# A change to a kernel

A Trainium2 kernel in Tile. Each change is traced through the code before it is run; then its result is given, and at the end why.

## The inputs

From the reference program:

~~~python
D_MODEL = 1024
BATCH = 1
SEQ = 512
DEPTH = 1
CHUNK = 64
QBLK = 128
EPS = 1e-6
REC_HEADS = 4
REC_DK = 128
REC_DV = 128
REC_W = REC_HEADS * REC_DV
ATT_HEADS = 8
ATT_DH = 64
ATT_W = ATT_HEADS * ATT_DH
IDX_HEADS = 8
IDX_DIM = 64
TOPK_MAX = 256
NUM_BUCKETS = 32
MAX_DISTANCE = 128
N_GROUPS = 4
EXPERTS_PER_GROUP = 4
N_EXPERTS = N_GROUPS * EXPERTS_PER_GROUP
TOP_K_EXPERTS = 2
D_EXPERT = 512
MIX_W = REC_W + ATT_W
IN_SIZES = (REC_HEADS * REC_DK,
            REC_HEADS * REC_DK,
            REC_W,
            REC_W,
            ATT_W, ATT_W, ATT_W,
            IDX_HEADS * IDX_DIM,
            IDX_DIM,
            IDX_HEADS)
D_IN = int(sum(IN_SIZES))
IN_OFFSETS = tuple(int(o) for o in np.cumsum(IN_SIZES)[:-1])
kernel_name = 'hymba_hgrn2_dsa_hmoe_block'
_drawn_inputs = setup_inputs
def setup_inputs(seed: int = 0) -> dict:
    key = jax.random.key(seed)
    ks = jax.random.split(key, 24)
    f32 = jnp.float32
    def nrm(k, shape, s):
        return jax.random.normal(k, shape, f32) * s
    D = D_MODEL
    return {
        'x': nrm(ks[0], (BATCH, SEQ, D), 1.0),
        'c': nrm(ks[1], (BATCH, D), 1.0),
        'w_ada': nrm(ks[2], (DEPTH, D, 6 * D), 0.5 * D ** -0.5),
        'b_ada': nrm(ks[3], (DEPTH, 6 * D), 0.02),
        'norm1_g': 1.0 + nrm(ks[4], (DEPTH, D), 0.02),
        'norm2_g': 1.0 + nrm(ks[5], (DEPTH, D), 0.02),
        'w_in': nrm(ks[6], (DEPTH, D, D_IN), D ** -0.5),
        'lb_logits': nrm(ks[7], (DEPTH + 1, REC_HEADS * REC_DK), 0.5),
        'rec_out_g': 1.0 + nrm(ks[8], (DEPTH, REC_W), 0.02),
        'q_norm_g': 1.0 + nrm(ks[9], (DEPTH, ATT_DH), 0.02),
        'k_norm_g': 1.0 + nrm(ks[10], (DEPTH, ATT_DH), 0.02),
        'idx_k_norm_g': 1.0 + nrm(ks[11], (DEPTH, IDX_DIM), 0.02),
        'idx_k_norm_b': nrm(ks[12], (DEPTH, IDX_DIM), 0.02),
        'attn_out_g': 1.0 + nrm(ks[13], (DEPTH, ATT_W), 0.02),
        'rel_bias': nrm(ks[14], (NUM_BUCKETS, ATT_HEADS), 0.5),
        'w_out': nrm(ks[15], (DEPTH, MIX_W, D), MIX_W ** -0.5),
        'w_rg': nrm(ks[16], (DEPTH, D, N_GROUPS), D ** -0.5),
        'b_rg': nrm(ks[17], (DEPTH, N_GROUPS), 0.01),
        'w_re': nrm(ks[18], (DEPTH, D, N_EXPERTS), D ** -0.5),
        'b_re': nrm(ks[19], (DEPTH, N_EXPERTS), 0.01),
        'w1': nrm(ks[20], (DEPTH, N_EXPERTS, D, D_EXPERT), D ** -0.5),
        'w3': nrm(ks[21], (DEPTH, N_EXPERTS, D, D_EXPERT), D ** -0.5),
        'w2': nrm(ks[22], (DEPTH, N_EXPERTS, D_EXPERT, D), D_EXPERT ** -0.5),
    }
def setup_inputs(seed=0):
    import zlib
    import numpy as np
    out = dict(_drawn_inputs(seed))
    spreads = {}
    factors = {'norm1_g': 3.739,
     'norm2_g': 5.973,
     'lb_logits': 6.725,
     'rec_out_g': 8.0,
     'q_norm_g': 8.0,
     'k_norm_g': 8.0,
     'idx_k_norm_g': 5.014,
     'idx_k_norm_b': 5.299,
     'attn_out_g': 8.0,
     'b_rg': 8.0,
     'b_re': 8.0}
    for name, (base, spread) in spreads.items():
        noise = np.random.default_rng([zlib.crc32(name.encode()), seed]).standard_normal(out[name].shape)
        drawn = base * np.exp(spread * noise) if base else spread * noise
        out[name] = __import__('jax').numpy.asarray(drawn.astype(out[name].dtype))
    for name, factor in factors.items():
        out[name] = (out[name] * factor).astype(out[name].dtype)
    return out
~~~

## The kernel

This version passes the check below. Parts that the changes do not touch are left out, as marked.

~~~python
from contextlib import ExitStack
import numpy as np
import concourse.bass as bass
import concourse.tile as tile
from concourse import mybir
from concourse._compat import with_exitstack
F32 = mybir.dt.float32
F32R = mybir.dt.float32r
BF16 = mybir.dt.bfloat16
I32 = mybir.dt.int32
U32 = mybir.dt.uint32
AF = mybir.ActivationFunctionType
OP = mybir.AluOpType
# ... lines 14 to 16 left out
T, D, P = 512, 1024, 128
KT = D // P
# ... lines 19 to 22 left out
WPB = 3
WX = 1
RING = 4
DDB = 6
MWB = 5
EWB = 8
TMP = {"nl": 3, "pt": 4, "sq": 2, "zs": 2}
TMP2 = {"nl": 2, "oh": 3, "sq": 2, "zs": 2}
TAIL = "f0 s0 g0 r0 f1 s1 g1 r1 f2 s2 g2 r2 k0 q0 v0 f3 s3 g3 r3 k1 q1 v1 k2 q2 v2 k3 q3 v3"
CROSS = 200
SAME = 120
WINDOW = 100
RANKS = "split -2 use -2 iq -1 topk 4 unit 1 att 1 hgrn 3 level 4 rows 3 ada 5 load 5 out 6 pz 7 post 0 first 3 norm -3 hx -1"
ADA_LEAD = 3
LATE = 1000
# ... lines 38 to 44 stand in the diff
POST_D = 1,
EITHER_D, EITHER_P = 1100, 2400
LOADS1 = 28
LOADS2 = 34
IK_PIECE, IQ0, RF0, RQ0, RI0, RG0, AQ0, AK0, AV0 = 0, 1, 5, 9, 13, 17, 21, 25, 29
RANK = {_a: int(_b) for _a, _b in zip(RANKS.split()[::2], RANKS.split()[1::2])}
CST = {}
_off = 0
for _n, _w in (("ident", 128), ("tok", 4), ("tokT", 4), ("tri", 128), ("slot", 128), ("bo64", 128), ("sel2", 128), ("hmask", 448)):
    CST[_n] = (_off, _off + _w)
    _off += _w
CST_W, CST_N = CST["tokT"][1], _off
# ... lines 57 to 63 stand in the diff
class Desk:
    def __init__(self):
        self.free = dict.fromkeys(("pe", "act", "dve", "pool", "dma", "port"), 1700.0)
        self.at, self.last = 0.0, None
        self.tasks, self.done, self.taken, self.count = [], {}, {}, 0
    def engine(self, eng, name):
        return Engine(self, eng, name)
    def issue(self, name, cost, port=False):
        start = max(self.free[name], self.at + (CROSS if self.last != name else 0 if name == "pe" else SAME))
        if port:
            start = max(start, self.free["port"])
        self.free[name] = self.at = start + cost
        if port:
            self.free["port"] = self.at
        self.last = name
    def move(self, size=1.0):
        t = self.free["dma"] = max(self.free["dma"], self.at) + 1460 * size
        return t + LATE
    def spawn(self, gen, name, rank):
        self.count += 1
        self.tasks.append(Task(gen, name, RANK[rank], self.at, self.last, self.count))
    def mark(self, name):
        self.done[name] = self.at
    def start(self, s):
        w, t = s.wait, s.ready
        if isinstance(w, tuple):
# ... lines 90 to 93 left out
            return max(t, self.done[kind, i]) if (kind, i) in self.done else None
        if isinstance(w, list):
            for n in w:
                if n not in self.done:
                    return None
                t = max(t, self.done[n])
# ... lines 100 to 107 left out
    def run(self, *names):
        while self.tasks if not names else not all(n in self.done for n in names):
# ... lines 110 to 119 left out
    def step(self, s, t):
        if not isinstance(s.wait, (str, dict)):
            s.ready = t
        self.at, self.last = s.ready, s.last
        try:
            s.wait = s.gen.send(s.pick)
            s.ready, s.last = self.at, self.last
# ... lines 127 to 137 left out
class Engine:
    RATE = {"act": 0.84, "dve": 1.04, "pool": 2.3}
    def __init__(self, desk, eng, name):
        self.desk, self.eng, self.name = desk, eng, name
    def __getattr__(self, op):
# ... lines 143 to 145 left out
        def call(*a, **k):
# ... lines 147 to 154 left out
            if self.name == "pe":
# ... lines 156 to 158 left out
                elif w.dtype == BF16:
                    cost = max(0.4167 * n, 28.0)
                elif o.shape[0] == 32:
# ... lines 162 to 168 left out
                if op in ("max", "activation") or op.startswith("reduce"):
                    n = int(np.prod(a[1].shape[1:])) + 100 * ("accum_out" in k)
                if op.startswith("tensor_scalar") or op in ("memset", "tensor_copy"):
                    src = a[1] if op != "memset" else None
                    if self.name == "pool" or src is None or getattr(src, "space", None) != PSUM:
                        rate *= 0.52
                cost = 60 + n * rate
            self.desk.issue(self.name, cost, port)
# ... lines 177 to 183 stand in the diff
    sp = nc.sync
    act, dve, pool, pe = (desk.engine(e, n) for e, n in (
        (nc.scalar, "act"), (nc.vector, "dve"), (nc.gpsimd, "pool"), (nc.tensor, "pe")))
    ctx.enter_context(tc.manual_schedule())
    cp = ctx.enter_context(tc.tile_pool(name="cp", bufs=1))
    dp = ctx.enter_context(tc.tile_pool(name="dp", bufs=1, space=DRAM))
    wp = ctx.enter_context(tc.tile_pool(name="wp", bufs=WPB))
    ar = ctx.enter_context(tc.tile_pool(name="ar", bufs=1))
    mp = ctx.enter_context(tc.tile_pool(name="mp", bufs=1))
    mixer = ctx.enter_context(ExitStack())
# ... lines 194 to 196 left out
    def ring(name="raw"):
        return ar.tile([P, D], F32, tag="raw", name=name, bufs=RING)
    def bank(shape=None, tag="a"):
        return ps.tile(shape or [P, 512], F32, tag=tag, name=tag, bufs=BANKS[tag])
    def slot_bank(shape=None, tag="a"):
        yield tag, BANKS[tag]
        return bank(shape, tag), desk.take(tag)
    def slot_banks(shape=None, tag="a"):
        while True:
            yield tag, BANKS[tag]
            yield tag, BANKS[tag] - 1
            i = desk.taken.get(tag, 0) - BANKS[tag]
            if i < 0 or (tag, i) in desk.done:
                return [(bank(shape, tag), desk.take(tag)) for _ in range(2)]
# ... lines 211 to 213 left out
    def slot_tmp(tag, name, shape=None, dtype=F32):
        yield tag, area[0][1][tag]
        return tmp(tag, name, shape, dtype), desk.take(tag)
    def slot_work(name, bufs, shape=None):
        yield name, bufs
        return work(name, shape, bufs), desk.take(name)
# ... lines 220 to 222 left out
    act.dma_start(vc, vec)
    act.dma_start(cs, cst[:, 0:CST_W])
# ... lines 225 to 230 left out
    def V(n, j=None):
        a, b = VEC[n]
        return vc[:, a:b] if j is None else vc[:, a + j:a + j + 1]
    ident = C("ident")
    eps = cp.tile([P, 1], F32, name="eps")
    dve.memset(eps, EPS)
    ones = cp.tile([P, P], F32, name="ones")
    dve.memset(ones, 1.0)
# ... lines 239 to 241 left out
    modD = dp.tile([8, 512], F32, name="modD")
# ... lines 243 to 247 left out
    def tmp(tag, name, shape=None, dtype=F32):
        own, bufs = area[0]
        return own.tile(shape or [P, T], dtype, tag=tag, name=name, bufs=bufs[tag])
# ... lines 251 to 253 left out
    pair = [None] * KT
    fresh = lambda kt, name, dtype=F32: place4(f"B{kt}", [P, 2, T], dtype, name)
    def set_mix(kt, v):
        yield "act"
        pair[kt] = fresh(kt, "mix", F32R)
        act.copy(pair[kt][:, 0], v)
        eng = yield from either(0.5)
        eng.tensor_tensor(pair[kt][:, 1], v, pair[kt][:, 0].bitcast(F32), op=OP.subtract)
        mark(("mix", kt))
    cT = cp.tile([P, 8], F32, name="cT")
    act.activation(cT, V("c"), AF.Exp, scale=-1.0)
    dve.tensor_scalar(cT, cT, 1.0, None, op0=OP.add)
    dve.reciprocal(cT, cT)
    dve.tensor_tensor(cT, cT, V("c"), op=OP.mult)
    order = [IK_PIECE] + [IQ0 + j for j in range(4)]
    for s in TAIL.split():
        order.append({"k": AK0, "q": AQ0, "v": AV0, "r": RI0, "f": RF0, "s": RQ0, "g": RG0}[s[0]] + int(s[1]))
    NZ = len(order)
    stream = [w_in[i] for i in order] + [w_out[i] for i in range(8)]
    raws, halves = {}, {}
    def fetch(n):
        if n < len(stream):
            raws[n] = ring()
            sp.dma_start(raws[n], stream[n])
# ... lines 278 to 297 stand in the diff
            halves[n] = wh, wl
            mark(("split", n))
            fetch(n + RING)
    g1b = mp.tile([P, D], F32, tag="g1b", name="g1b")
    hx = [None] * KT
    hp = ExitStack()
    hd = hp.enter_context(tc.tile_pool(name="hd", bufs=1))
    cB = hd.tile([P, 8, 32], F32, name="cB")
    dve.tensor_copy(cB, cT[:, :, None].to_broadcast([P, 8, 32]))
    sel4 = hd.tile([P, 1], F32, name="sel4")
    dve.reduce_sum(sel4, ident[:, 0:P:32], axis=AX)
    sc1 = hd.tile([P, KT], F32, name="sc1")
    dve.tensor_scalar(sc1, V("sc1b"), 1.0, None, op0=OP.add)
    gs1 = hd.tile([P, KT], F32, name="gs1")
    sh1 = hd.tile([P, KT], F32, name="sh1")
    xt, chunk = [], {}
    for i in range(4):
        xt.append(hd.tile([P, 2, T], F32, name="xt", bufs=4))
        sp.dma_start(xt[i].rearrange("p a b -> p (a b)"), xT[i])
        desk.done["xt", i] = desk.move()
# ... lines 318 to 321 left out
    def chunk_gen():
        for k in range(KT):
            yield [("chunk", k - 3)] * (k > 2)
            chunk[k] = hd.tile([P, KT, 2 * P], F32, name="chunk", bufs=3)
            sp.dma_start(chunk[k].rearrange("p a b -> p (a b)"), w_ada1[k])
            desk.done["ada1", k] = desk.move(2.0)
            if k < RING:
                fetch(k)
            if k == RING:
                sp.dma_start(relb, rel)
                sp.dma_start(t5s, t5)
                sp.dma_start(ts.rearrange("p a b -> p (a b)"), cst[:, CST["tri"][0]:CST["slot"][1]])
                desk.done["line0"] = desk.move(0.3)
    def square_gen():
        acc = hd.tile([P, T], F32, name="accx")
        for i in range(4):
# ... lines 338 to 342 left out
            for j in range(2):
                if i + j:
                    dve.tensor_tensor(acc, sq[:, 0] if i == 0 else acc, sq[:, j], op=OP.add)
        ms, mb = yield from slot_bank()
        yield "pe"
        pe.matmul(ms, ones, acc, start=True, stop=True)
# ... lines 349 to 352 left out
    def norm1_gen():
        for k in range(KT):
            yield [("ada1", k)]
            bk, mb = yield from slot_bank()
            for j in range(KT):
                yield "pe"
                g = j % 4
                pe.matmul(bk[32 * g:32 * g + 32, 0:256], cB[:, j], chunk[k][:, j], start=j < 4, stop=j > 3)
# ... lines 361 to 363 left out
            act.copy(row.rearrange("p a b -> p (a b)"), bk[:, 0:256])
            yield "pe"
            for i in range(2):
                pe.matmul(bk[:, 256 + i:257 + i], row[:, i], sel4, start=True, stop=True)
            yield "dve"
            dve.tensor_scalar(gs1[:, k:k + 1], bk[:, 256:257], sc1[:, k:k + 1], V("n1g", k), op0=OP.add, op1=OP.mult)
            dve.tensor_scalar(sh1[:, k:k + 1], bk[:, 257:258], V("sh1b", k), None, op0=OP.add)
            mark(mb)
            spawn(hx_gen(k), ("hx", k), "hx")
    def hx_gen(k):
# ... lines 374 to 381 left out
        dve.scalar_tensor_tensor(hx[k][:, 1], v, sh1[:, k:k + 1], hx[k][:, 0].bitcast(F32), op0=OP.add,
                                 op1=OP.subtract)
    def line_gen():
# ... lines 385 to 388 left out
        pool.tensor_scalar_mul(own0, ident, -float(T))
        pool.tensor_tensor(own0, own0, trib, op=OP.add)
        line = hd.tile([8, 640], F32, name="line")
        for c0, c1 in ((0, 512), (512, 640)):
            pl, mb = yield from slot_bank()
# ... lines 394 to 399 left out
    def mm3(o, ah, al, bh, bl, start, stop):
        pe.matmul(o, ah, bh, start=start, stop=False)
        pe.matmul(o, ah, bl, start=False, stop=False)
        pe.matmul(o, al, bh, start=False, stop=stop)
    def mm3_halves(outs, a, ca, b, cb, stop):
        for sa, sb in ((0, 0), (0, 1), (1, 0)):
            for i, o in enumerate(outs):
                r = slice(64 * i, 64 * i + 64)
                pe.matmul(o, a[r, sa, ca], b[r, sb, cb], start=sa + sb == 0, stop=stop and sa == 1)
    def z_gen(ns, tag):
        for n in ns:
            i = order[n]
            yield [("split", n)]
            z, me = yield from slot_bank(tag=tag)
            wh, wl = halves.pop(n)
            for k in range(KT):
                yield [("hx", k)]
                yield "pe"
                kc = slice(k * P, (k + 1) * P)
                mm3(z, wh[:, kc], wl[:, kc], hx[k][:, 0], hx[k][:, 1], k == 0, k == KT - 1)
# ... lines 420 to 428 left out
        desk.free[e] = t
    desk.at, desk.last = 4000, None
# ... lines 431 to 437 left out
    run("line", *[("hx", k) for k in range(KT)])
    hp.close()
    for j in range(4):
        pool.dma_start(lineR[2 * j:2 * j + 2], lineD[2 * j:2 * j + 2, None, :].to_broadcast([2, P, 640]))
# ... lines 442 to 444 left out
    recs = rp.enter_context(tc.tile_pool(name="recs", bufs=1, side="right"))
    area[0] = heads, TMP
    csm = heads.tile([P, 256], F32, name="csm")
    sp.dma_start(csm, cst[:, CST["bo64"][0]:CST["sel2"][1]])
    hmask = recs.tile([P, 448], F32, name="hmask")
    sp.dma_start(hmask, cst[:, CST["hmask"][0]:])
    hmask = hmask.bitcast(U32)
    idm = ident.bitcast(U32)
# ... lines 453 to 455 left out
    dve.tensor_copy(identb, ident)
# ... lines 457 to 464 left out
    def ik_gen(j, z, zn):
        zs, me = yield from slot_tmp("zs", "zs")
        yield "act"
        act.copy(zs, z)
        mark(zn)
        mu, mb = yield from slot_bank()
        yield "pe"
        pe.matmul(mu, on128[0:64], zs[0:64], start=True, stop=True)
        pw, wb = yield from slot_bank([P, 4, P])
        yield "pe"
        for t in range(4):
            pe.transpose(pw[:, t], zs[:, t * P:(t + 1) * P], ident)
        xc, mx = yield from slot_tmp("zs", "xc")
        sq, ms = yield from slot_tmp("sq", "sq")
        yield "dve"
        dve.scalar_tensor_tensor(xc[0:64], mu[0:64], -2.0, zs[0:64], op0=OP.mult, op1=OP.add)
# ... lines 481 to 487 left out
        va, mb = yield from slot_bank()
# ... lines 489 to 495 left out
        dve.tensor_scalar(xc[0:64], xc[0:64], V("ikg")[0:64], V("ikb")[0:64], op0=OP.mult, op1=OP.add)
        mark(ms)
        yield "act"
        for o in (0, 64):
            act.copy(ikT[o:o + 64, 0], xc[0:64])
# ... lines 501 to 503 left out
        mark(mx)
    scores = keys("scores", [P, 1024], F32)
    score = [None, heads.tile([P, 256], F32, name="score1"), scores[:, 0:384], scores[:, 512:1024]]
    def iq_gen(j, z, zn):
        iqT = pair[4 + j] = fresh(4 + j, "iq", F32R)
        yield "act"
        act.copy(iqT[:, 0], z)
# ... lines 511 to 513 left out
        yield ["ik"] + ([("iq", j - 1, 3)] if j else [])
        for b in range(1, 4):
# ... lines 516 to 518 left out
            mm3_halves([pp[:, :n] for pp, _ in banks], iqT, slice(b * P, (b + 1) * P), ikT, slice(0, n), True)
            for i, (pp, me) in enumerate(banks):
                spawn(score_gen(j, b, i, pp, me), ("iq", j, b, i), "iq")
        yield [("iq", j, b, i) for b in range(1, 4) for i in range(2)]
        mark(("iq", j, 3))
    def score_gen(j, b, i, pp, me):
# ... lines 525 to 535 left out
        else:
            dve.scalar_tensor_tensor(score[b], r[:, :n], w, score[b], op0=OP.mult, op1=OP.add)
# ... lines 538 to 551 left out
    lbm = cp.tile([P, 4], F32, name="lbm")
    dve.tensor_tensor(lbm, V("lb0"), V("lb1"), op=OP.max)
    dve.tensor_tensor(lbc[:, 0], V("lb0"), lbm, op=OP.subtract)
    dve.tensor_tensor(lbc[:, 1], V("lb1"), lbm, op=OP.subtract)
    act.activation(lbc, lbc, AF.Exp)
    dve.tensor_tensor(lbm, lbc[:, 0], lbc[:, 1], op=OP.add)
    dve.reciprocal(lbm, lbm)
    dve.tensor_tensor(lbc[:, 0], lbc[:, 0], lbm, op=OP.mult)
# ... lines 560 to 566 stand in the diff
    for a in atn:
        pool.memset(a, 0.0)
    fT, vR = [None] * 4, [None] * 4
    def sigmoid(z):
        s, me = yield from slot_tmp("nl", "sg")
        yield "act"
        act.activation(s, z, AF.Exp, scale=-1.0)
        yield "act"
        act.activation(s, s, AF.Ln, bias=ones[:, 0:1])
# ... lines 576 to 579 left out
    def rf_gen(h, z, zn):
# ... lines 581 to 583 left out
        dve.tensor_scalar(fT[h], s, lbc[:, 1, h:h + 1], lbc[:, 0, h:h + 1], op0=OP.mult, op1=OP.add)
        mark(me)
    def rq_gen(h, z, zn):
        s, me = yield from sigmoid(z)
        pair[h] = fresh(h, "qg")
        dve.tensor_tensor(pair[h][:, 0], z, s, op=OP.mult)
        mark(me)
        mark(zn)
    def rg_gen(h, z, zn):
# ... lines 593 to 595 left out
        dve.scalar_tensor_tensor(pair[h][:, 1], z, V("recg", h), s, op0=OP.mult, op1=OP.mult)
        mark(me)
        mark(zn)
    def value_gen(z, zn, dst, name, need):
        zs, me = yield from slot_tmp("zs", "zs")
        yield "act"
        act.copy(zs, z)
        mark(zn)
        yield need
        pv, mb = yield from slot_bank([P, 4, P])
        yield "pe"
        for t in range(4):
            pe.transpose(pv[:, t], zs[:, t * P:(t + 1) * P], ident)
# ... lines 609 to 611 left out
        act.copy(v, pv)
        mark(mb)
        dst(v)
    def ri_gen(h, z, zn):
        return value_gen(z, zn, lambda v: vR.__setitem__(h, v), "v", [("hgrn", h - 2)] * (h > 1))
    def level_gen(l, k, q, qf, b, an):
        m = 1 << l
        if l == 0:
            lt, rt = k, qf.rearrange("p (s c) -> p s c", s=4)
        else:
            dd, me = yield from slot_work("dd", DDB)
            bv = b.rearrange("p (n c) -> p n c", c=2 * m)
            dv = dd.rearrange("p (n c) -> p n c", c=2 * m)
# ... lines 625 to 627 left out
            eng.tensor_tensor(dv, bv, bv[:, :, m - 1:m].to_broadcast([P, T // (2 * m), 2 * m]), op=OP.subtract)
# ... lines 629 to 634 left out
            lt = dd
            rt = dd.rearrange("p (s n c) -> p s n c", s=4, c=2 * m)[:, :, :, m:]
        pg, mb = yield from slot_bank([P, 4, 64])
# ... lines 638 to 646 left out
        else:
# ... lines 648 to 654 left out
            dve.copy_predicated(ov, mv[:, None].to_broadcast([P, 4, n, m]), gv)
# ... lines 656 to 659 left out
    def hgrn_gen(h):
        yield [(c, h) for c in "fqg"] + [("hgrn", h - 2)] * (h > 1)
        f, q, g = fT[h], pair[h][:, 0], pair[h][:, 1]
# ... lines 663 to 666 left out
        qf = work("qf", [P, T // 2])
        yield "dve"
        dve.tensor_tensor(qf, q[:, 1::2], f[:, 1::2], op=OP.mult)
        k = f
        dve.tensor_scalar(k, f, -1.0, 1.0, op0=OP.mult, op1=OP.add)
        for t in range(4):
            tt = slice(t * P, (t + 1) * P)
            dve.tensor_tensor_scan(b[:, tt], ones, lf[:, tt], 0.0, OP.mult, OP.add)
        mark(ml)
        an = atn[h % 2]
        for l in range(7):
            spawn(level_gen(l, k, q, qf, b, an), ("level", h, l), "level")
        spawn(end_gen(h, k, q, b, an), ("state", h), "hgrn")
        eb = ebs[h] = work("eb")
        yield "act"
        act.activation(eb, b, AF.Exp)
        mark(("eb", h))
        yield [("state", h)]
        S = carry[h]
        yield "dve"
        dve.tensor_tensor(eb[:, P:], q[:, P:], eb[:, P:], op=OP.mult)
# ... lines 688 to 691 left out
        for t in range(4):
            tt = slice(t * P, (t + 1) * P)
# ... lines 694 to 712 left out
    def end_gen(h, k, q, b, an):
        dd, me = yield from slot_work("dd", DDB)
# ... lines 715 to 727 left out
        keT = work("keT", [P, 3, P])
# ... lines 729 to 733 left out
        for t in range(4):
            tt = slice(t * P, (t + 1) * P)
# ... lines 736 to 745 left out
        S = carry[h] = work("S", [P, 3, P])
        yield "dve"
        dve.tensor_copy(S[:, 0], pS[:, 0])
        for t in (1, 2):
            dve.scalar_tensor_tensor(S[:, t], S[:, t - 1], ebs[h][:, t * P + 127:t * P + 128], pS[:, t],
                                     op0=OP.mult, op1=OP.add)
        mark(mb)
    kT, qT, vT = [None] * 4, [None] * 4, [None] * 4
    def qk_gen(j, lst, g, z, zn):
# ... lines 755 to 757 left out
        ms, mb = yield from slot_bank()
# ... lines 759 to 772 left out
        act.copy(lst[j][:, 0], sq)
# ... lines 774 to 778 left out
    def pair_gen(j, b, u, Wb, den, nmx, PT, nls):
# ... lines 780 to 782 left out
        if MASK_P[b]:
            for i, (nl, _) in enumerate(nls):
                yield "pool"
                pool.tensor_tensor(nl[:, :n], adds[i], negm[:, NOFF[b]:NOFF[b] + n], op=OP.add)
# ... lines 787 to 789 left out
        mm3_halves([pl[:, :n] for pl, _ in banks], qT[j], slice(b * P, (b + 1) * P), kT[j], slice(0, n), MASK_P[b])
# ... lines 791 to 793 left out
        for i in range(2):
            spawn(unit_gen(j, b, i, u, den, nmx, PT, *nls[i], *banks[i], adds[i]), ("unit", j, b, i), "unit")
    def unit_gen(j, b, i, u, den, nmx, PT, nl, mn, pl, mb, add):
        n = NB[b]
        yield "dve"
        dve.tensor_tensor_reduce(nl[:, :n], pl[:, :n], add, 1.0, 3e38, OP.add, OP.min, nmx[:, b, i:i + 1])
# ... lines 800 to 807 left out
        mp_ = desk.take("pt")
        pt, mb = yield from slot_bank([P, 4, P])
        yield "pe"
        for kc in range(b + 1):
            pe.transpose(pt[:, kc], nl[:, kc * P:(kc + 1) * P], ident)
        mark(mn)
        eng, cp_ = (act, act.copy) if i else (dve, dve.tensor_copy)
# ... lines 815 to 818 left out
        if i:
            yield [("unit", j, b, 0)]
            yield "pe"
            for kc in range(b + 1):
                for s in range(2):
                    pe.matmul(u[64 * s:64 * s + 64, b * P:(b + 1) * P], vT[j][:, kc, 64 * s:64 * s + 64],
                              PT[b, s][:, kc * P:(kc + 1) * P], start=kc == 0, stop=kc == b)
            mark(PT["mark", b, 0])
            mark(PT["mark", b, 1])
    def attend_gen(j):
# ... lines 829 to 832 left out
        desk.at = desk.move()
# ... lines 834 to 836 left out
        u, mu = yield from slot_bank(tag="u")
        PT = {}
        for b in range(4):
# ... lines 840 to 842 left out
            spawn(pair_gen(j, b, u, Wb, den, nmx, PT, nls), ("pair", j, b), "unit")
        yield [("den", j, b, i) for b in range(4) for i in range(2)]
        pd, mb = yield from slot_bank([P, 4, P])
        yield "pe"
        for b in range(4):
            pe.transpose(pd[0:2, b], den[:, b], ident)
        d2, md = yield from slot_work("d2", 1, [2, T])
# ... lines 850 to 856 left out
        ms, mb = yield from slot_bank()
# ... lines 858 to 862 left out
        act.activation(sq, ms, AF.Ln)
        act.activation(sq, sq, AF.Exp, scale=-0.5)
        mark(mb)
        yield "dve"
        dve.scalar_tensor_tensor(sq, u, V("attg", j), sq, op0=OP.mult, op1=OP.mult)
        mark(mu)
        yield from set_mix(4 + j, sq)
        mark(me)
# ... lines 871 to 894 stand in the diff
                    dve.scalar_tensor_tensor(acc, t, cT[:, k:k + 1], acc, op0=OP.mult, op1=OP.add)
# ... lines 896 to 917 stand in the diff
            pieces += [(w1, e, q) for q in range(4)] + [(w3, e, q) for q in range(4)]
        if e:
            pieces += [(w2, e - 1, q) for q in range(4)]
    NP = len(pieces)
    early = mw = None
    spots = [lambda: early.tile([P, D], F32, tag="w", name="w", bufs=EWB)] * EWB
    spots += [lambda: mw.tile([P, D], F32, tag="w", name="w", bufs=MWB)] * MWB
    spots += [ring] * RING
    spots += [lambda: mp.tile([P, D], F32, tag="g1b", name="w"), lambda: place4("A7", [P, D], F32, "w")]
# ... lines 927 to 930 left out
    held, split_w = {}, {}
    def load(n, eng=sp):
        if n < NP and n not in held:
            src, e, q = pieces[n]
            held[n] = spots[n % NS]()
            eng.dma_start(held[n], src[e][:, q * D:(q + 1) * D])
    def loads(n):
        for i in range(n):
# ... lines 939 to 945 stand in the diff
            load(n)
            desk.at = max(desk.at, desk.move() - 2000)
            yield None
    kinds = [(IK_PIECE, ik_gen, lambda j: "ik", "iq"), (IQ0, iq_gen, lambda j: ("iq", j), "iq"),
             (RF0, rf_gen, lambda j: ("f", j), "use"), (RQ0, rq_gen, lambda j: ("q", j), "use"),
             (RI0, ri_gen, lambda j: ("v_r", j), "use"), (RG0, rg_gen, lambda j: ("g", j), "use"),
             (AQ0, lambda j, *z: qk_gen(j, qT, qgn, *z), lambda j: ("aq", j), "use"),
             (AK0, lambda j, *z: qk_gen(j, kT, V("kg"), *z), lambda j: ("ak", j), "use"),
             (AV0, av_gen, lambda j: ("av", j), "use")]
# ... lines 955 to 962 stand in the diff
    for t in range(4):
        sp.dma_start(xm[t], x[t * P:(t + 1) * P, :])
        desk.done["x", t] = desk.move()
    gs2b, sh2b, g2b = (place4(f"A{4 + i}", [P, D], F32, n) for i, n in enumerate(("gs2b", "sh2b", "g2b")))
    rbb = mp.tile([P, 20], F32, name="rbb")
    wr = mp.tile([P, KT, 20], F32, name="wr")
    L = mp.tile([P, 4, 24], F32, name="L")
    pool.memset(L, LOW)
# ... lines 971 to 973 left out
    pool.dma_start(rbb, bass.AP(tensor=rb.tensor, offset=rb.offset, ap=[[0, P], [1, 20]]))
    pool.dma_start(wr.rearrange("p k c -> p (k c)"), w_r)
    def rows_gen():
        yield ["ada1"]
        mod_rows(gs2b, 4)
        mod_rows(sh2b, 2)
        mod_rows(g2b, 6)
        n2b = place4("A7", [P, D], F32, "n2b")
        sp.dma_start(n2b, bass.AP(tensor=n2g.tensor, offset=n2g.offset, ap=[[0, P], [1, D]]))
        desk.at = desk.move()
        yield "dve"
        dve.scalar_tensor_tensor(gs2b, gs2b, 1.0, n2b, op0=OP.add, op1=OP.mult)
        pc, mo = yield from slot_bank(tag="o")
        for kh in range(2):
            shT, m1 = yield from slot_tmp("zs", "shT")
            gsT, m2 = yield from slot_tmp("zs", "gsT")
            for src, dst in ((sh2b, shT), (gs2b, gsT)):
                pt, mb = yield from slot_bank([P, 4, P])
                yield "pe"
                for k in range(4):
                    pe.transpose(pt[:, k], src[:, (4 * kh + k) * P:(4 * kh + k + 1) * P], ident)
                yield "act"
                act.copy(dst, pt.rearrange("p a b -> p (a b)"))
# ... lines 997 to 1005 left out
            dve.tensor_tensor(w4, w4, gc.to_broadcast([P, 4, 20]), op=OP.mult)
            mark(m2)
        yield "dve"
        dve.tensor_tensor(cb, pc[:, 0:20], rbb, op=OP.add)
        mark(mo)
    h2s, routed, px = [None] * 4, {}, []
    def out_gen():
        nonlocal mw, sel, oh0, pair2
        for half in range(2):
            if half:
# ... lines 1016 to 1021 stand in the diff
                                ("e2", 8, -MARK), ("er", 16, None)):
                    routed[n] = mw.tile([P, 4, w], F32, name=n)
                    if v:
                        pool.memset(routed[n], v)
                sel = mw.tile([P, 4, 16], BF16, name="sel")
                oh0 = tmp("sq", "oh0", [P, 4, P])
                pair2 = mw.tile([P, 4, 16, 5], BF16, name="pair")
# ... lines 1029 to 1055 stand in the diff
        yield "dve"
        dve.tensor_tensor(xm[t][:, cc], xm[t][:, cc], o, op=OP.add)
        mark(mz)
    sel = oh0 = pair2 = None
    def post_gen(t):
        yield [("add", 1, 0, t)] + [("post", t - 2)] * (t > 1)
        if t > 1:
            yield [("place", t - 2)]
        h2 = (place4(f"B{t}", [P, D], F32, "h2") if t < 2 else
              mw.tile([P, D], F32, tag=("yo", "xe")[t - 2], name="h2"))
        hT = place4(f"B{2 + t % 2}", [P, KT, P], F32, "hT")
        pr, mr = yield from slot_bank([P, 20], tag="uo"[t % 2])
        for kh in range(2):
            if kh:
                yield [("add", 1, 1, t)]
            cc = slice(512 * kh, 512 * kh + 512)
            spawn(norm_gen(t, kh, h2), ("norm", t, kh), "post")
            pt, mb = yield from slot_bank([P, 4, P])
            yield "pe"
            for k in range(4):
                pe.transpose(pt[:, k], xm[t][:, (kh * 4 + k) * P:(kh * 4 + k + 1) * P], ident)
            if kh:
                mark(("turned", t))
            eng, cp_ = (dve, dve.tensor_copy) if kh in POST_D else (act, act.copy)
# ... lines 1080 to 1083 left out
            for k in range(4 * kh, 4 * kh + 4):
                pe.matmul(pr, hT[:, k], wr[:, k], start=k == 0, stop=k == KT - 1)
# ... lines 1086 to 1090 left out
        dve.scalar_tensor_tensor(L[:, t, 4:], pr, ss2[:, t:t + 1], cb, op0=OP.mult, op1=OP.add)
        mark(mr)
        spawn(store_gen(t, h2), ("store", t), "post")
        r = routed
        for f in (lambda: dve.reduce_max(r["g1"][:, t, 0:1], L[:, t, 4:8], axis=AX),
# ... lines 1096 to 1098 left out
                  lambda: dve.tensor_tensor(r["em"][:, t].rearrange("p (g e) -> p g e", g=4),
                                            L[:, t, 8:].rearrange("p (g e) -> p g e", g=4),
                                            r["gm"][:, t, 4:8, None].to_broadcast([P, 4, 4]), op=OP.add),
# ... lines 1102 to 1107 left out
        p0, mb = yield from slot_bank([P, 1])
# ... lines 1109 to 1116 left out
    def norm_gen(t, kh, h2):
        cc = slice(512 * kh, 512 * kh + 512)
        sc, me = yield from slot_tmp("nl", "sc")
        yield "act"
        act.activation(sc, xm[t][:, cc], AF.Square, accum_out=hsq[:, t, kh:kh + 1])
# ... lines 1122 to 1127 left out
        else:
            yield "dve"
            dve.tensor_scalar(hsq[:, t, 0:1], hsq[:, t, 0:1], 1.0 / D, EPS, op0=OP.mult, op1=OP.add)
    def store_gen(t, h2):
# ... lines 1132 to 1140 left out
        pool.tensor_tensor(h2, h2, sh2b, op=OP.add)
        act.dma_start(h2D[t * P:(t + 1) * P, :], h2)
        act.dma_start(out[t * P:(t + 1) * P, :], xm[t])
    def first_gen():
        yield ["out", ("store", 0), ("sel", 0), ("turned", 3)] + [("add", 1, 1, t) for t in range(4)]
        for _ in range(2):
            t, _m = yield from slot_bank([P, 4, P], "z")
            px.append(t)
            yield "pe"
            pe.matmul(px[-1], onesb, trib[:, 0:1, None].to_broadcast([P, 4, P]), start=True, stop=False)
        for t in range(4):
            yield [("store", t), ("sel", t)] + [("pr", 3)] * (t > 0)
            for k in range(KT):
# ... lines 1154 to 1156 left out
    spawn(rows_gen(), "rows", "rows")
    spawn(out_gen(), "out", "out")
    spawn(first_gen(), "first", "first")
# ... lines 1160 to 1162 left out
    idx = mw.tile([P, 16], I32, name="idx")
    wts = mw.tile([P, 16], F32, name="wts")
    posb = mw.tile([P, 4, 16], BF16, name="posb")
# ... lines 1166 to 1169 left out
    def add_rows(y, ix):
        pool.indirect_dma_start(out=out, out_offset=bass.IndirectOffsetOnAxis(ap=ix, axis=0),
                                in_=y, in_offset=None, bounds_check=T - 1, oob_is_err=False, compute_op=OP.add)
    def gather(e):
        XE[e] = mw.tile([P, D], F32, tag="yo" if e == 1 else "xe", name="xe")
# ... lines 1175 to 1197 left out
    dve.tensor_tensor(comb, comb, w.to_broadcast([P, 4, 16]), op=OP.mult)
# ... lines 1199 to 1210 left out
    def split2(n):
        if n >= NP or n in split_w:
            return
        raw = held[n]
        own = mw if n % (WPB + WX) >= WPB else wp
        wh = own.tile([P, D], F32R, tag="wh", name="wh", bufs=WX if own is mw else WPB)
        wl = own.tile([P, D], F32R, tag="wl", name="wl", bufs=WX if own is mw else WPB)
        act.copy(wh, raw)
        dve.tensor_tensor(wl, raw, wh.bitcast(F32), op=OP.subtract)
# ... lines 1220 to 1250 left out
    def up(e, w, mid=None):
        xh, xl = XT[e]
        o = pq.tile([P, 512], F32, tag=f"h{w}", name="h")
        for n in range(4):
            if n == 2 and mid:
                mid()
            wh, wl = piece()
# ... lines 1258 to 1277 left out
    def down(e, mid=None):
        a, b = HT.pop(e)
        o = [pq.tile([P, 512], F32, tag=f"y{c}", name="y") for c in range(2)]
        for k in range(4):
            wh, wl = piece()
            for c in range(2):
                cc = slice(512 * c, 512 * c + 512)
# ... lines 1285 to 1288 left out
        for c in range(2):
            cc = slice(512 * c, 512 * c + 512)
            dve.scalar_tensor_tensor(y[:, cc], o[c], wts[:, e:e + 1], g2b[:, cc], op0=OP.mult, op1=OP.mult)
        add_rows(y, idx[:, e:e + 1])
    def further():
# ... lines 1294 to 1299 left out
        for c in range(1, 4):
            with tc.For_i(0, 16) as e:
# ... lines 1302 to 1317 left out
                xT = mw.tile([P, KT, P], F32, tag="w", name="xTf", bufs=MWB)
                for kh in range(2):
                    pt = pq.tile([P, 4, P], F32, tag="t", name="pt", bufs=2)
                    for k in range(4):
                        pe.transpose(pt[:, k], xe[:, (kh * 4 + k) * P:(kh * 4 + k + 1) * P], ident)
                    act.copy(xT[:, kh * 4:kh * 4 + 4], pt)
                hs = []
                for src in (w1, w3):
                    o = pq.tile([P, 512], F32, tag=f"h{src is w3:d}", name="h")
                    for n in range(4):
                        raw = mw.tile([P, D], F32, tag="w", name="raw", bufs=MWB)
                        sp.dma_start(raw, src[one].rearrange("e p c -> (e p) c")[:, n * D:(n + 1) * D])
                        for i in range(2):
                            k = 2 * n + i
                            pe.matmul(o, xT[:, k], raw[:, 512 * i:512 * i + 512], start=k == 0, stop=k == KT - 1)
# ... lines 1333 to 1336 left out
                hT = mw.tile([P, 4, P], F32, tag="w", name="hTf", bufs=MWB)
                pt = pq.tile([P, 4, P], F32, tag="t", name="pt", bufs=2)
                for k in range(4):
                    pe.transpose(pt[:, k], s[:, k * P:(k + 1) * P], ident)
                act.copy(hT, pt)
                o = [pq.tile([P, 512], F32, tag=f"y{i}", name="y") for i in range(2)]
                for k in range(4):
                    raw = mw.tile([P, D], F32, tag="w", name="raw", bufs=MWB)
                    sp.dma_start(raw, w2[one].rearrange("e p c -> (e p) c")[:, k * D:(k + 1) * D])
                    for i in range(2):
                        pe.matmul(o[i], hT[:, k], raw[:, 512 * i:512 * i + 512], start=k == 0, stop=k == 3)
                y = mw.tile([P, D], F32, tag="yo", name="yo", bufs=1)
                for i in range(2):
                    cc = slice(512 * i, 512 * i + 512)
                    dve.scalar_tensor_tensor(y[:, cc], o[i], wt, g2b[:, cc], op0=OP.mult, op1=OP.mult)
# ... lines 1352 to 1381 left out
def _constants():
    c = np.zeros((P, CST_N), np.float32)
    def put(n, a):
        o = CST[n][0]
        c[:a.shape[0], o:o + a.shape[1]] = a
    s = np.arange(P)[:, None]
    put("ident", np.eye(P))
    put("bo64", (s // 64 == s.T // 64) / 64.0)
# ... lines 1390 to 1394 left out
    put("hmask", hm.reshape(P, 448))
    put("tri", s < s.T)
    put("sel2", np.arange(2)[:, None] == s.T // 64)
    put("tok", s + P * np.arange(4)[None])
    put("tokT", s + P * np.arange(4)[None] - T)
    put("slot", np.broadcast_to(np.arange(P)[None], (P, P)))
# ... lines 1401 to 1407 left out
    t5 = (np.arange(32)[:, None] == bucket[None]).astype(np.float32)
    return c, t5
def _layout(a):
    f = {}
    f["x"] = a["x"][0]
    f["xT"] = f["x"].T.reshape(4, 2, P, T).transpose(0, 2, 1, 3).reshape(4, P, 2 * T)
    f["w_ada"] = a["w_ada"][0]
    wa = f["w_ada"][:, :2 * D].reshape(KT, P, 2, KT, P)[:, :, ::-1]
    f["w_ada1"] = wa.transpose(3, 1, 0, 2, 4).reshape(KT, P, 2 * D)
    wi = a["w_in"][0]
    def piece(cols):
        return cols.reshape(KT, P, P).transpose(1, 0, 2).reshape(P, KT * P)
    ik = np.concatenate([wi[:, 4096:4168], np.zeros((D, 56), wi.dtype)], axis=1)
    offs = [(3584, 4), (512, 4), (0, 4), (1024, 4), (1536, 4), (2048, 4), (2560, 4), (3072, 4)]
    f["w_in"] = np.stack([piece(ik)] + [piece(wi[:, o + P * j:o + P * j + P]) for o, n in offs for j in range(n)])
    wo = a["w_out"][0].reshape(2, 2, 2, P, 2, 512).transpose(0, 4, 1, 3, 2, 5)
    f["w_out"] = wo.reshape(8, P, D)
    f["w_r"] = np.concatenate([a["w_rg"][0], a["w_re"][0]], axis=1).reshape(KT, P, 20).transpose(1, 0, 2).reshape(P, 160)
    for n, kt, w in (("w1", 8, 512), ("w3", 8, 512), ("w2", 4, 1024)):
        f[n] = a[n][0].reshape(16, kt, P, w).transpose(0, 2, 1, 3).reshape(16, P, kt * w)
    v = np.zeros((P, VEC_W), np.float32)
    def put(n, b):
        v[:, VEC[n][0]:VEC[n][1]] = b.reshape(VEC[n][1] - VEC[n][0], P).T
    ba = a["b_ada"][0].reshape(6, D)
    put("c", a["c"][0])
    put("sh1b", ba[0])
    put("sc1b", ba[1])
    put("n1g", a["norm1_g"][0])
    put("lb0", a["lb_logits"][0])
    put("lb1", a["lb_logits"][1])
    put("recg", a["rec_out_g"][0])
# ... lines 1439 to 1452 stand in the diff
    arrays = _layout({n: np.asarray(a) for n, a in inputs.items()})
    nc = bacc.Bacc("TRN2", target_bir_lowering=False, num_devices=1)
    args = [nc.dram_tensor(f"in_{n}_dram", arrays[n].shape, mybir.dt.from_np(arrays[n].dtype),
                           kind="ExternalInput").ap() for n in _INS]
    out = nc.dram_tensor("out_0_dram", (T, D), F32, kind="ExternalOutput").ap()
    with tile.TileContext(nc) as tc:
        hymba_kernel(tc, *args, out)
    r = run_bass_kernel_spmd(nc, [{f"in_{n}_dram": arrays[n] for n in _INS}], core_ids=[0])
    return r.results[0]["out_0_dram"].reshape(1, T, D)
~~~

## The check

Each version is built for the chip and then run in the instruction-level simulator with its race detector on. The run must end, and the outputs must be finite and agree with the reference within bounds. A version can fail by a data race, a semaphore race, a deadlock, NaN or inf, wrong values, a read of memory that it has not written, or a refusal by the build. The simulator fills memory that was never written with NaN and refuses most reads of bytes that still belong to an earlier tile. Tile gives a tile its slot at its first write; tiles of one tag take their slots in the order in which the code first writes them, while other ready work may be reordered; a deadlock over slots is found when the kernel is built.

## Change 1, to the kernel above

~~~diff
--- before.py
+++ after.py
@@ -38,7 +38,6 @@
 HEAD_TAG = "zzou"
 HEAD = len(HEAD_TAG)
 BANKS = {"a": 4, "z": 2, "o": 1, "u": 1}
-ADA1 = "ik"
 DD_R = 1
 MASK_P = [False, False, True, True]
 H2_D = 0, 1
@@ -57,7 +56,7 @@
 VEC = {}
 _off = 0
 for _n, _w in (("c", 8), ("sc1b", 8), ("sh1b", 8), ("n1g", 8), ("lb0", 4), ("lb1", 4), ("recg", 4),
-               ("qg", 1), ("kg", 1), ("ikg", 1), ("ikb", 1), ("attg", 4)):
+               ("qg", 1), ("kg", 1), ("ikg", 1), ("ikb", 1), ("attg", 4), ("mod", 32)):
     VEC[_n] = (_off, _off + _w)
     _off += _w
 VEC_W = _off
@@ -177,7 +176,7 @@
             return r
         return call
 @with_exitstack
-def hymba_kernel(ctx, tc, x, xT, w_ada1, w_ada, w_in, w_out, w_r, w1, w3, w2, vec, rows, n2g, rb, rel, cst, t5, out):
+def hymba_kernel(ctx, tc, x, xT, w_ada1, w_ada, w_in, w_out, w_r, w1, w3, w2, vec, n2g, rb, rel, cst, t5, out):
     nc = tc.nc
     desk = Desk()
     spawn, mark, run = desk.spawn, desk.mark, desk.run
@@ -278,20 +277,22 @@
             desk.done["raw", n] = desk.move()
     def split_gen():
         for n in range(len(stream)):
-            yield ([("raw", n)] + [("used", n - (WPB if n >= HEAD + WPB else HEAD))] * (n >= HEAD)
-                   + ["ada0"] * (n >= NZ))
+            need = ["mw"] if n == NZ + 5 else [("used", n - (WPB if HEAD + WPB <= n < NZ + 5 else HEAD if n < NZ else 4))]
+            yield [("raw", n)] + (need if HEAD <= n < NZ else ["ada0"] * (n >= NZ))
             raw = raws.pop(n)
             if n >= NZ:
                 eng = yield from either(1.0)
                 rv = raw.rearrange("p (k c) -> p k c", k=2)
                 c = (n - NZ) // 2 % 2
                 eng.tensor_tensor(rv, rv, g1b[:, None, c * 512:c * 512 + 512].to_broadcast([P, 2, 512]), op=OP.mult)
+                yield need
             yield "act"
             if WPB <= n < HEAD:
                 wh, wl = (place4(f"B{2 * (n - WPB) + i}", [P, D], F32R, "wB") for i in range(2))
             else:
-                wh = wp.tile([P, D], F32R, tag="wh", name="wh")
-                wl = wp.tile([P, D], F32R, tag="wl", name="wl")
+                own, bufs = (mw, WX) if n == NZ + 5 else (wp, WPB)
+                wh = own.tile([P, D], F32R, tag="wh", name="wh", bufs=bufs)
+                wl = own.tile([P, D], F32R, tag="wl", name="wl", bufs=bufs)
             act.copy(wh, raw)
             eng = yield from either(1.0)
             eng.tensor_tensor(wl, raw, wh.bitcast(F32), op=OP.subtract)
@@ -560,7 +561,7 @@
     dve.tensor_scalar(lbc[:, 1], lbc[:, 0], -1.0, 1.0, op0=OP.mult, op1=OP.add)
     qgn = cp.tile([P, 1], F32, name="qgn")
     dve.tensor_scalar(qgn, V("qg"), -0.125, None, op0=OP.mult)
-    RIGHT = ("dd", "acc0", "acc1")[:3 * DD_R] + ("f", "b", "eb", "qf", "keT", "S", "v", "atn0", "atn1")
+    RIGHT = ("dd", "acc")[:2 * DD_R] + ("f", "b", "eb", "qf", "keT", "S", "v", "atn0", "atn1")
     def work(name, shape=None, bufs=2):
         return (recs if name in RIGHT else heads).tile(shape or [P, T], F32, tag=name, name=name, bufs=bufs)
     atn = [work(f"atn{i}", [P, 4, P], 1) for i in range(2)]
@@ -871,24 +872,23 @@
     def mod_rows(dst, r):
         pool.dma_start(dst, bass.AP(tensor=modD.tensor, offset=modD.offset + r * 512, ap=[[0, P], [1, D]]))
         return desk.move()
-    def ada_gen(i, parts, after):
-        yield after
+    def ada_gen():
+        yield ["ik"]
         loaded = []
         def load_gen():
-            for n in range(4 * KT):
+            for n in range(8 * KT):
                 g, k = divmod(n, KT)
-                yield [("ada", i, n - ADA_LEAD)] * (n >= ADA_LEAD)
+                yield [("ada", n - ADA_LEAD)] * (n >= ADA_LEAD)
                 t, me = yield from slot_work("dd", DDB)
-                c = parts[g // 2] * D + g % 2 * 512
-                sp.dma_start(t, w_ada[k * P:(k + 1) * P, c:c + 512])
+                sp.dma_start(t, w_ada[k * P:(k + 1) * P, 2 * D + g * 512:2 * D + g * 512 + 512])
                 loaded.append((t, me))
-                desk.done["adaw", i, n] = desk.move(0.5)
-        spawn(load_gen(), ("adal", i), "ada")
-        for g in range(4):
-            acc, ma = yield from slot_work(f"acc{i}", 1)
+                desk.done["adaw", n] = desk.move(0.5)
+        spawn(load_gen(), "adal", "ada")
+        for g in range(8):
+            acc, ma = yield from slot_work("acc", 2)
             for k in range(KT):
                 n = g * KT + k
-                yield [("adaw", i, n)]
+                yield [("adaw", n)]
                 t, me = loaded[n]
                 yield "dve"
                 if k:
@@ -896,22 +896,25 @@
                 else:
                     dve.tensor_scalar(acc, t, cT[:, 0:1], None, op0=OP.mult)
                 mark(me)
-                mark(("ada", i, n))
+                mark(("ada", n))
             bk, mb = yield from slot_bank([P, P])
             yield "pe"
             for q in range(4):
-                pe.matmul(bk[32 * q:32 * q + 32], ones[:, 0:32], acc[:, q * P:(q + 1) * P], start=True, stop=True)
-            quarters = lambda r: r[4 * i + g:4 * i + g + 1, :].rearrange("a (q c) -> (a q) c", q=4)
-            pool.dma_start(acc[0:P:32, P:2 * P], quarters(rows))
-            desk.at += 2500
-            yield "dve"
-            dve.tensor_tensor(acc[:, 0:P], bk, acc[:, P:2 * P], op=OP.add)
+                r = slice(32 * q, 32 * q + 32)
+                pe.matmul(bk[r], ones[:, 0:32], acc[:, q * P:(q + 1) * P], start=True, stop=False)
+                pe.matmul(bk[r], V("mod", 4 * g + q).to_broadcast([P, 32]), ident, start=False, stop=True)
+            yield "act"
+            act.copy(acc[:, 0:P], bk)
             mark(mb)
-            pool.dma_start(quarters(modD), acc[0:P:32, 0:P])
+            pool.dma_start(modD[g:g + 1, :].rearrange("a (q c) -> (a q) c", q=4), acc[0:P:32, 0:P])
             mark(ma)
-        if i == 0:
-            desk.at += 2500
-            desk.at = mod_rows(g1b, 0)
+            if g == 1:
+                spawn(g1_gen(), "ada0", "ada")
+        desk.at += 2500
+    def g1_gen():
+        yield None
+        desk.at += 2500
+        desk.at = mod_rows(g1b, 0)
     pieces = []
     for e in range(17):
         if e < 16:
@@ -939,7 +942,7 @@
             load(i)
     def early_gen():
         nonlocal early
-        yield [("hgrn", 3)] + ["ada0", "ada1"] * DD_R
+        yield [("hgrn", 3), "ada0"] + ["ada1"] * DD_R
         rp.close()
         early = ctx.enter_context(tc.tile_pool(name="early", bufs=1, side="right", reuse_waits="tile"))
         for n in range(EWB):
@@ -955,8 +958,7 @@
     spawn(z_gen(range(HEAD, NZ), "z"), "z", "pz")
     for b in (1, 2, 3):
         spawn(topk_gen(b), ("topk", b), "topk")
-    spawn(ada_gen(0, (2, 3), ["ik"]), "ada0", "ada")
-    spawn(ada_gen(1, (4, 5), [ADA1]), "ada1", "ada")
+    spawn(ada_gen(), "ada1", "ada")
     spawn(early_gen(), "early", "load")
     run("z")
     xm = [place4(f"A{t}", [P, D], F32, "xm") for t in range(4)]
@@ -1016,6 +1018,7 @@
                 yield [("att", j) for j in range(4)] + ["rows", "early"]
                 gp.close()
                 mw = ctx.enter_context(tc.tile_pool(name="mw", bufs=1, reuse_waits="tile"))
+                mark("mw")
                 area[0] = mw, TMP2
                 loads(EWB + MWB)
                 for n, w, v in (("g1", 8, -MARK), ("gm", 8, None), ("em", 16, None), ("e8", 8, None),
@@ -1029,27 +1032,26 @@
                 pool.tensor_copy(pair2[:, :, :, 0], C("tok")[:, 0:1, None].to_broadcast([P, 4, 16]))
                 pool.tensor_tensor(pair2[:, :, :, 1], C("tokT")[:, :, None].to_broadcast([P, 4, 16]),
                                    C("tok")[:, 0:1, None].to_broadcast([P, 4, 16]), op=OP.subtract)
-            for c in range(2):
-                cc = slice(c * 512, (c + 1) * 512)
+            for a, b in ((a, b) for a in range(4) for b in range(2)):
+                c, t = (b, a) if half else (a // 2, a % 2 * 2 + b)
+                tt = slice(t * P, (t + 1) * P)
                 n = NZ + half * 4 + c * 2
-                for t in range(4):
-                    tt = slice(t * P, (t + 1) * P)
-                    if half and c:
-                        spawn(post_gen(t), ("post", t), "post")
-                    o, mz = yield from slot_bank(tag="z")
-                    for p in range(2):
-                        yield [("split", n + p)]
-                        wh, wl = halves[n + p]
-                        for k in range(2):
-                            kt = 4 * half + 2 * p + k
-                            yield [("mix", kt)]
-                            mx = pair[kt]
-                            kc = slice(k * 512, k * 512 + 512)
-                            yield "pe"
-                            mm3(o, mx[:, 0, tt], mx[:, 1, tt], wh[:, kc], wl[:, kc], p + k == 0, p + k == 2)
-                        if t == 3:
-                            mark(("used", n + p))
-                    spawn(add_gen(half, c, t, o, mz), ("add", half, c, t), "use")
+                if half and c:
+                    spawn(post_gen(t), ("post", t), "post")
+                o, mz = yield from slot_bank(tag="z")
+                for p in range(2):
+                    yield [("split", n + p)]
+                    wh, wl = halves[n + p]
+                    for k in range(2):
+                        kt = 4 * half + 2 * p + k
+                        yield [("mix", kt)]
+                        mx = pair[kt]
+                        kc = slice(k * 512, k * 512 + 512)
+                        yield "pe"
+                        mm3(o, mx[:, 0, tt], mx[:, 1, tt], wh[:, kc], wl[:, kc], p + k == 0, p + k == 2)
+                    if t == 3:
+                        mark(("used", n + p))
+                spawn(add_gen(half, c, t, o, mz), ("add", half, c, t), "use")
     def add_gen(half, c, t, o, mz):
         cc = slice(c * 512, (c + 1) * 512)
         yield [("x", t)] + [("add", 0, c, t)] * half
@@ -1439,14 +1441,14 @@
     for n, s in (("qg", "q_norm_g"), ("kg", "k_norm_g"), ("ikg", "idx_k_norm_g"), ("ikb", "idx_k_norm_b")):
         put(n, np.concatenate([a[s][0], a[s][0]]))
     put("attg", a["attn_out_g"][0])
+    put("mod", ba[2:6])
     f["vec"] = v
-    f["rows"] = ba[2:6].reshape(8, 512)
     f["n2g"] = a["norm2_g"]
     f["rb"] = np.concatenate([a["b_rg"], a["b_re"]], axis=1)
     f["rel"] = a["rel_bias"]
     f["cst"], f["t5"] = _constants()
     return {n: np.ascontiguousarray(b) for n, b in f.items()}
-_INS = ["x", "xT", "w_ada1", "w_ada", "w_in", "w_out", "w_r", "w1", "w3", "w2", "vec", "rows", "n2g", "rb", "rel", "cst", "t5"]
+_INS = ["x", "xT", "w_ada1", "w_ada", "w_in", "w_out", "w_r", "w1", "w3", "w2", "vec", "n2g", "rb", "rel", "cst", "t5"]
 def kernel(**inputs):
     import concourse.bacc as bacc
     from concourse.bass_utils import run_bass_kernel_spmd
~~~

### Trace

**Step 1, hunks in order.**
- `ADA1` is removed.
- `VEC` gains `("mod", 32)`, 128 more bytes per partition in `vc`.
- The signature loses `rows`.
- `split_gen` gets new waits. Piece NZ+5 goes to `mw` tags `wh`/`wl`, and the slot wait moves after the g1b multiply.
- `RIGHT` names `acc` instead of `acc0`, `acc1`.
- `ada_gen` becomes one generator of 8 groups with `acc` bufs 2. The bias comes through PE, and `g1_gen` is new.
- `early_gen` now waits for "ada0" whatever `DD_R` is.
- One spawn replaces two.
- `mark("mw")` is new.
- The `out_gen` loop is reordered for half 1.
- Host side: `put("mod", ba[2:6])`, and `rows` is dropped from `f` and `_INS`.

**Step 2, arguments and layout.** `_INS` reads `..., w2, vec, n2g, rb, rel, cst, t5`. The signature has the same order with `out` last, so nothing is shifted. `put("mod", ...)` reshapes (4, 1024) to (32, 128) and transposes to [128, 32], so column m holds flat elements 128m to 128m+127. For g=0, q=0 column 0 holds elements 0..127. For g=5, q=2 column 22 starts at 2816 = 5·512 + 2·128. For g=7, q=3 column 31 is the last. The bytes come with the existing `act.dma_start(vc, vec)`. The allocation of `vc` is left out. `VEC_W` is recomputed from the same table, and the host array has width `VEC_W` too. The growth is small.

**Step 3, is the bias matmul legal and right?** `pe.matmul(bk[r], V("mod", 4 * g + q).to_broadcast([P, 32]), ident, start=False, stop=True)`: stationary is [128, 32] with step 0 along columns, moving is [128, 128], output is 32 partitions by 128 fp32 columns. The result is out[m, n] = sum over k of mod[k]·ident[k, n] = mod[n] on every row. Both operands are fp32 in SBUF, dim 0 steps one row, and the output starts at 0/32/64/96. The Trainium skill's fast-weight-load limits concern non-fp32 weights, and it states no bar on a zero step. The sizes fit a bank.

**Step 4, accumulation bits.** Can one quarter's start clear another's sum? The Trainium skill's PSUM page has `first_mm` clear the bank only over the quadrants written. For q=0 the start touches partitions 0..31, then the second matmul adds on the same 128 columns. q=1 touches 32..63, and q=3 touches 96..127. Each quadrant opens and closes its own group, and all of `bk` [P, P] is written before `act.copy(acc[:, 0:P], bk)`. Both matmuls use the full 128 rows, so no differing row tiles meet in the bank.

**Step 5, acc and modD.** The copy overwrites columns 0..127 of `acc`, which the q=0 matmul reads. It also reads `bk`, written by all eight matmuls, so Tile's tracked dependences put it after them. The DMA then takes partitions 0, 32, 64, 96, each holding its quarter: [4, 128] into row g as (4, 128). The old column was `parts[g//2]*D + g%2*512` with parts 2,3 then 4,5. The new `2 * D + g * 512` gives the same for g=0 (2D), g=3 (3D+512) and g=7 (5D+512). Readers at rows 0, 2, 4, 6 therefore find gate1, shift2, scale2 and gate2.

**Step 6, slots of acc and dd.** `slot_work("acc", 2)` and the `work(..., 2)` inside it agree. g=2 waits for mark 0 and g=7 for mark 5. `("dd", "acc")[:2 * DD_R]` puts both in `recs`, where two bufs equal the former one plus one. Loader: n=0,1,2 have no ("ada", ...) wait, n=3 waits ("ada", 0), n=63 waits ("ada", 60), so in the traced order at most three of the loader's own `dd` tiles are not yet consumed. Consuming a load needs DVE and an `acc` slot, and each group also needs an "a" bank, PE, an ACT copy and a Pool DMA. Keys ("ada", n) and ("adaw", n) differ from ("ada1", k), so no false completion arises.

**Step 7, g1_gen.** It is spawned when g == 1, after the DMA writes of modD rows 0 and 1 have been issued. `yield None` is a form that `early_gen` also uses. `mod_rows(g1b, 0)` reads 1024 elements, rows 0 and 1. `modD` is a tile, so the read waits for both writes. Finishing sets "ada0". `early_gen` still waits for "ada0" and "ada1" before `rp.close()`, so no `acc` or `dd` user of the ada work remains to be issued.

**Step 8, split_gen slots.** HEAD=4, WPB=3, NZ=33.
- n=3 sits in B0/B1. n=4 waits used 0, n=6 waits used 2, n=7 waits used 4.
- n=33 waits used 30, n=36 waits used 33, n=37 waits used 34.
- n=38 waits "mw" and uses `mw`.
- The wp order is then 35, 36, 37, 39, 40. 39 takes 35's slot and waits used 35 (39−4). 40 takes 36's slot and waits used 36.

Each wait names exactly the displaced tile. For n≥NZ the first yield has raw and "ada0", so g1b is written before the multiply, and `yield need` precedes the wh write.

**Step 9, can the wait on "mw" close a cycle?** `mw` opens after att 0..3, "rows" and "early". Those need z pieces (n<33), the ada work and mixes, not splits 38..40. Half 0 needs 33..36 only. `mark("mw")` follows the assignment through `nonlocal`, so `split_gen` reads a real pool. Half 1 holds 37, 39, 40 in `wp` and 38 in `mw`: four live pieces in 3+1 slots. 39 and 40 need used 35 and 36, marked at half 0, c=1, t=3. There is no cycle.

**Step 10, out_gen order.** Half 0: a=0,b=0 gives c=0,t=0; a=1,b=1 gives c=0,t=3; a=2,b=0 gives c=1,t=0; a=3,b=1 gives c=1,t=3. This is the old order. Half 1 gives (c0,t0), (c1,t0), ..., (c0,t3), (c1,t3). n is 37 or 39, and all eight outputs are covered once. `used` is marked at t==3, the last use in both halves. Each group has one "z" bank, released by its add.

**Step 11, does the earlier post_gen overwrite live mixes?** post 0 writes B0 (h2) and B2 (hT). Half 1 reads `pair[4..7]`, held in B4..B7, while `pair[0..3]` had their last reads in half 0, already issued. `post_gen` waits ("add",1,0,t), then ("add",1,1,t) before columns 512 onward. Banks "u" and "o" are free because att and rows are done.

**Step 12, mw tags later.** `split2` uses the same `mw` tags `wh`/`wl`, shape and `bufs=WX`, so that pair adds no new size. Its calls are in left-out lines. `first_gen` waits for "out", and by then the matmuls on piece 38 are issued. The raw ring stops at piece 40. Piece loads in half 1 are `loads(EWB + MWB)`, 13 spots, none of them ring or g1b.

**Step 13, weighing.** No printed line gives a fault. The riskiest new access is piece 38 in `mw` beside 37, 39 and 40. It is closed by `need = ["mw"] if n == NZ + 5` and the n−4 waits. Residual risk lies in the step-0 stationary operand and in unseen space near the limit. The forecast is that the version passes.

Verdict before the run: it passes the check (chance of passing: 85 in 100).

### Result

The version passed the check. It also gave the right result on a Trainium2 chip.

## Why change 1 passed

A near version deadlocked:

~~~text
DeadlockException: Deadlock detected!
Tile dd_3496 (needed by I-3497, InstDMACopy from kernel.py::885) is waiting for a slot of tag 'dd' (without tag= or offset=, a tile's tag is its name) of pool 'recs' (bufs=6); all of that tag's slots are held by dd_3292, dd_3329, dd_3419, dd_3469, dd_3484, dd_3488.
Tile wl_3448 (needed by I-3452, InstTensorTensor from kernel.py::146) is waiting for a slot of tag 'wl' (without tag= or offset=, a tile's tag is its name) of pool 'wp' (bufs=3); all of that tag's slots are held by wh_3402, wl_3356, wl_3403.
If the tiles on a line above must be live at the same time, raise bufs= for their tag or give some of them another tag.
[cut]
~~~

From that version to this one:

~~~diff
--- before.py
+++ after.py
@@ -278,7 +278,6 @@
     def split_gen():
         for n in range(len(stream)):
-            late = n - NZ - 4
-            yield ([("raw", n)] + [("used", NZ + 1 + late // 2 if late >= 0 else n - (WPB if n >= HEAD + WPB else HEAD))]
-                   * (n >= HEAD) + ["ada0"] * (n >= NZ))
+            need = ["mw"] if n == NZ + 5 else [("used", n - (WPB if HEAD + WPB <= n < NZ + 5 else HEAD if n < NZ else 4))]
+            yield [("raw", n)] + (need if HEAD <= n < NZ else ["ada0"] * (n >= NZ))
             raw = raws.pop(n)
             if n >= NZ:
@@ -287,13 +286,12 @@
                 c = (n - NZ) // 2 % 2
                 eng.tensor_tensor(rv, rv, g1b[:, None, c * 512:c * 512 + 512].to_broadcast([P, 2, 512]), op=OP.mult)
+                yield need
             yield "act"
-            if late >= 0:
-                wh = wp.tile([P, D], F32R, tag=("wh", "wl")[late % 2], name="wh")
-                wl = wp.tile([P, D], F32R, tag="wl", name="wl")
-            elif WPB <= n < HEAD:
+            if WPB <= n < HEAD:
                 wh, wl = (place4(f"B{2 * (n - WPB) + i}", [P, D], F32R, "wB") for i in range(2))
             else:
-                wh = wp.tile([P, D], F32R, tag="wh", name="wh")
-                wl = wp.tile([P, D], F32R, tag="wl", name="wl")
+                own, bufs = (mw, WX) if n == NZ + 5 else (wp, WPB)
+                wh = own.tile([P, D], F32R, tag="wh", name="wh", bufs=bufs)
+                wl = own.tile([P, D], F32R, tag="wl", name="wl", bufs=bufs)
             act.copy(wh, raw)
             eng = yield from either(1.0)
@@ -1021,4 +1019,5 @@
                 gp.close()
                 mw = ctx.enter_context(tc.tile_pool(name="mw", bufs=1, reuse_waits="tile"))
+                mark("mw")
                 area[0] = mw, TMP2
                 loads(EWB + MWB)
~~~

In half 1 the changed order takes t first. At t=0 it needs pieces 37 and 38 for c=0, then 39 and 40 for c=1, and all four stay in use until t=3. `wp` has only three slots per tag (WPB = 3).

This version holds 37, 39 and 40 in `wp` and 38 in `mw` through `own, bufs = (mw, WX) if n == NZ + 5 else (wp, WPB)`. Piece 38 waits for "mw"; 39 and 40 wait for used 35 and 36, which half 0 marks.

The near version put 38 and 40 wholly under "wl", through `tag=("wh", "wl")[late % 2]`. Pieces 37 to 40 then needed 1 + 2 + 1 + 2 = 6 slots of a tag with 3. The message shows one wh and two wl tiles holding "wl". Likely `wh_3402` and `wl_3403` are piece 38, `wl_3356` is piece 37 and the waiting `wl_3448` is piece 39. Its wait, used 35, is met in half 0, but 37 is freed only in half 1.

Half 1 waits for "rows", and so for "ada1", whose load `dd_3496` waits too; likely its consumers stand behind the blocked tensor_tensor. The message names the tiles that hold the slots; that a slot is freed only after its tile's last use is Tile's rule, which the message does not state. The build stopped it, so nothing reached a chip.

The trace in hindsight. The forecast was right. Steps 8 and 9 decided it: they counted four live pieces in 3+1 slots, matched 39 and 40 to the displaced 35 and 36, and followed "mw" back to its opening. The result settles the two doubts left in step 13: the step-0 stationary operand of the bias matmul gave the right result in the simulator and on the chip, and the space sufficed. Step 12 rested partly on left-out `split2` calls, and steps 2 and 13 on the unseen `vc` allocation and space total. Step 9 did not mention that in-order engine work behind a blocked split can stop the ada work, which the near run likely shows.

To carry over. When a loop reorder makes more streamed tiles live at once, count the live tiles per tag against `bufs`, and check that each slot wait names the tile displaced and is met before the new loop needs the piece.
